# A change to a kernel

A Trainium2 kernel in Tile. Each change is traced through the code before it is run; then its result is given, and at the end why.

## The inputs

From the reference program:

~~~python
D_MODEL = 1024
BATCH = 1
SEQ = 512
DEPTH = 2
N_MIXERS = 3
BLOCK = 128
ROPE_THETA = 500000.0
ROPE_FRAC = 4
EPS = 1e-6
NEG_INF = -1e30
A_HEADS = 8
A_QK_DIM = 128
A_ROPE_DIM = A_QK_DIM // ROPE_FRAC
A_NOPE_DIM = A_QK_DIM - A_ROPE_DIM
A_V_DIM = 128
A_KV_RANK = 256
IDX_HEADS = 16
IDX_DIM = 64
TOPK_MAX = 256
B_HEADS = 16
B_KV_HEADS = 4
B_HEAD_DIM = 64
B_WINDOW = 128
C_HEADS = 8
C_HEAD_DIM = 128
C_BRANCHES = ((128, 1), (512, 4), (2048, 16))
MEM_LEN = 256
MEM_HEADS = 4
MEM_HEAD_DIM = 64
MEM_WIDTH = MEM_HEADS * MEM_HEAD_DIM
D_FF = 2816
CONV_WIDTH = 3
MIX_WIDTH = 1024
OUT_IN = MIX_WIDTH + MEM_WIDTH
A_SPLITS = (A_HEADS * A_QK_DIM, A_KV_RANK, A_ROPE_DIM, IDX_HEADS * IDX_DIM, IDX_DIM, IDX_HEADS, MEM_WIDTH)
B_SPLITS = (B_HEADS * B_HEAD_DIM, B_KV_HEADS * B_HEAD_DIM, B_KV_HEADS * B_HEAD_DIM, MEM_WIDTH)
C_SPLITS = (C_HEADS * C_HEAD_DIM, C_HEADS * C_HEAD_DIM, C_HEADS * C_HEAD_DIM, MEM_WIDTH)
N_A = len(range(0, DEPTH, N_MIXERS))
EXPAND = 2
def setup_inputs(seed=0):
    out = dict(first_inputs(seed))
    for name, value in second_inputs(seed + 1).items():
        if name != "x":
            out[name + "_2"] = value
    return out
def setup_inputs(seed=0):
    import zlib
    import numpy as np
    out = dict(_drawn_inputs(seed))
    spreads = {}
    factors = {'g_mem': 8.0,
     'a_kv_norm': 6.797,
     'b_sinks': 5.94,
     'f_conv_b': 2.875,
     'a_norm_2': 5.295,
     'kv_norm_2': 64.0,
     'cmp_pos_k_2': 58.858,
     'cmp_pos_v_2': 30.176,
     'b_norm_2': 64.0,
     'final_norm_2': 29.799,
     'g_ffn': 3.87}
    for name, (base, spread) in spreads.items():
        noise = np.random.default_rng([zlib.crc32(name.encode()), seed]).standard_normal(out[name].shape)
        drawn = base * np.exp(spread * noise) if base else spread * noise
        out[name] = __import__('jax').numpy.asarray(drawn.astype(out[name].dtype))
    for name, factor in factors.items():
        out[name] = (out[name] * factor).astype(out[name].dtype)
    return out
~~~

## The kernel

This version passes the check below. Parts that the changes do not touch are left out, as marked.

~~~python
from contextlib import ExitStack, contextmanager
import numpy as np
import concourse.bass as bass
import concourse.tile as tile
from concourse import mybir
from concourse._compat import with_exitstack
F32 = mybir.dt.float32
FR = mybir.dt.float32r
I32 = mybir.dt.int32
AF = mybir.ActivationFunctionType
ALU = mybir.AluOpType
AX = mybir.AxisListType
PSUM = bass.MemoryType.PSUM
S = 512
# ... lines 15 to 29 left out
):
    _COLS[_name] = (_n, _w)
    _n += _w
NPAR = _n
ROW_OFF = [0, 128, 384, 768]
PT_OFF = [0, 512, 1024, 896]
WAIT = object()
LOADED = object()
class Queue:
    def __init__(self, kern):
        self.kern = kern
# ... lines 41 to 48 stand in the diff
            task[2] = 1
            return self.advance(task)
# ... lines 51 to 57 stand in the diff
    def step(self):
        for task in list(self.sides):
            try:
                self.advance(task)
            except StopIteration:
                self.sides.remove(task)
        for n, task in enumerate(self.tasks[:2]):
            try:
                if self.advance(task) is not WAIT:
                    self.ahead()
                    return True
            except StopIteration:
                self.tasks.pop(n)
                return True
        return False
    def fill(self, n):
        while n > 0 and self.tasks and self.step():
            n -= 1
    def until(self, name):
        n = 0
        while any(t[1] == name for t in self.tasks + self.sides):
            n = 0 if self.step() else n + 1
            assert n < 100
    def drain(self):
        n = 0
        while self.tasks or self.sides:
            n = 0 if self.step() else n + 1
            assert n < 100
def run(gen):
    for _ in gen:
        pass
def pipeline(heads, skew, queue, fill):
    n = len(heads)
    for i in range(-skew, n):
# ... lines 92 to 97 left out
        queue.fill(fill)
# ... lines 99 to 103 left out
class Kern:
    def __init__(self, ctx, tc, d, out, npg=51):
# ... lines 106 to 110 left out
        self.whp = pool("wh", 3)
        self.wlp = pool("wl", 3)
        self.smp = pool("sm", 24)
        self.ps_mm = pool("ps_mm", 2, space=PSUM)
        self.ps_s = pool("ps_s", 2, space=PSUM)
        self.ps_t = pool("ps_t", 2, space=PSUM)
        self.ps_o = pool("ps_o", 2, space=PSUM)
        self.wn = self.bn = 0
        self.wlive, self.wmax = 0, 3
# ... lines 120 to 132 left out
    def ysplit(self, src):
        hl = []
        for _ in range(2):
            hl.append(self.yp.tile([128, S], FR, tag="y", name="y") if self.yfree else self.page(FR))
# ... lines 137 to 139 left out
    def page(self, dt=F32):
        return self.pgp.tile([128, S], dt, tag="pg", name="pg")
    def sm(self, n, dt=F32):
        t = self.smp.tile([128, 16], dt, tag="sm", name="sm")
        return t[:, 0:n]
    def mmt(self):
        return self.ps_mm.tile([128, S], F32, tag="mm", name="mm")
    def anyb(self):
        self.bn += 1
        return (self.mmt, self.tt, self.ot)[self.bn % 3]()
    def st(self):
        return self.ps_s.tile([128, S], F32, tag="s", name="s")
    def tt(self):
        return self.ps_t.tile([128, S], F32, tag="t", name="t")
    def ot(self):
        return self.ps_o.tile([128, S], F32, tag="o", name="o")
# ... lines 156 to 158 left out
    def split(self, src, hi, lo, he="A", le="V"):
        nc = self.nc
        if he == "A":
            nc.scalar.copy(out=hi, in_=src)
# ... lines 163 to 166 left out
    def mul(self, out, a, b, e="V"):
        (self.nc.vector if e == "V" else self.nc.gpsimd).tensor_tensor(out=out, in0=a, in1=b, op=ALU.mult)
    def add(self, out, a, b, e="V"):
        (self.nc.vector if e == "V" else self.nc.gpsimd).tensor_tensor(out=out, in0=a, in1=b, op=ALU.add)
    def mm(self, out, lhsT, rhs, start, stop):
        self.nc.tensor.matmul(out=out, lhsT=lhsT, rhs=rhs, start=start, stop=stop)
    def mm3(self, out, lh, ll, rh, rl, start, stop):
        self.mm(out, lh, rh, start, False)
        self.mm(out, lh, rl, False, False)
        self.mm(out, ll, rh, False, stop)
    def wload(self, dram, c0, cn):
        nc = self.nc
        raw = self.wrp.tile([128, 1024], F32, tag="wr", name="wr")
        nc.sync.dma_start(out=raw[:, 0:cn], in_=dram[:, c0:c0 + cn])
        hi = self.whp.tile([128, 1024], FR, tag="wh", name="wh")
        lo = self.wlp.tile([128, 1024], FR, tag="wl", name="wl")
        self.wn += 1
        dve = self.lo_dve and self.wn % self.lo_dve == 0
        self.split(raw[:, 0:cn], hi[:, 0:cn], lo[:, 0:cn], "A", "V" if dve else "P")
        return hi, lo
    def proj(self, *args, **kw):
        run(self.proj_g(*args, **kw))
    def proj_g(self, ps, dram, rhs, M=128, chunk=8, K=None, first=0):
        K = (K or len(rhs)) - first
        n = -(-K // chunk)
        per = -(-K // n)
        ws = []
        def load():
            c0 = per * len(ws)
            ws.append(self.wload(dram, (first + c0) * M, (min(K, c0 + per) - c0) * M))
            self.wlive += 1
        for k in range(K):
            if k // per == len(ws):
                load()
                if k == 0:
                    yield LOADED
            while first + k >= len(rhs):
                yield WAIT
            wh, wl = ws[k // per]
            rh, rl = rhs[first + k]
            sl = slice((k % per) * M, (k % per + 1) * M)
            self.mm3(ps, wh[:, sl], wl[:, sl], rh, rl, k == 0, k == K - 1)
            if k % per == 2 and len(ws) < n and self.wlive < self.wmax:
                load()
            if k % per == per - 1 or k == K - 1:
                self.wlive -= 1
            yield
    def setup(self):
# ... lines 215 to 217 left out
        self.ident = const.tile([128, 128], F32, name="ident")
        nc.gpsimd.memset(self.ident, 1.0)
        nc.gpsimd.affine_select(out=self.ident, in_=self.ident, pattern=[[1, 128]], compare_op=ALU.is_equal,
                                fill=0.0, base=0, channel_multiplier=-1)
# ... lines 222 to 227 left out
        nc.gpsimd.affine_select(out=self.cmask[:, 384:512], in_=self.cmask[:, 384:512], pattern=[[-1, 128]],
                                compare_op=ALU.is_ge, fill=NEG, base=0, channel_multiplier=1)
        self.bmask = const.tile([128, 256], F32, name="bmask")
        nc.gpsimd.memset(self.bmask, 0.0)
        nc.gpsimd.affine_select(out=self.bmask, in_=self.bmask, pattern=[[-1, 256]],
                                compare_op=ALU.is_ge, fill=NEG, base=128, channel_multiplier=1)
        nc.gpsimd.affine_select(out=self.bmask, in_=self.bmask, pattern=[[1, 256]],
                                compare_op=ALU.is_ge, fill=NEG, base=-1, channel_multiplier=-1)
        self.kmask = const.tile([128, 4, 32], F32, name="kmask")
        nc.gpsimd.memset(self.kmask, 0.0)
        nc.gpsimd.affine_select(out=self.kmask, in_=self.kmask, pattern=[[128, 4], [-16, 32]],
                                compare_op=ALU.is_ge, fill=NEG, base=-31, channel_multiplier=1)
    def rope_angles(self, pos, both):
# ... lines 241 to 250 left out
        nc.vector.tensor_scalar(out=ang, in0=posf, scalar1=self.col("inv"), scalar2=None, op0=ALU.mult)
        yield
        for shift in (0.25, 0.0):
            k = self.page()
            nc.vector.tensor_scalar(out=k, in0=ang, scalar1=float(np.float32(1 / twopi)), scalar2=shift,
                                    op0=ALU.mult, op1=ALU.add)
# ... lines 257 to 260 left out
            for n, c in enumerate((c1, c2, c3)):
                nc.vector.scalar_tensor_tensor(out=r, in0=k, scalar=-c, in1=r if n else ang, op0=ALU.mult, op1=ALU.add)
# ... lines 263 to 266 left out
            both.append(r)
            yield
    def rope_sin(self, both):
        for r in both:
            self.nc.scalar.activation(out=r, in_=r, func=AF.Sin)
        self.nc.vector.tensor_scalar(out=both[1], in0=both[1], scalar1=self.col("sgn"), scalar2=None, op0=ALU.mult)
        return both
    def scaled_rows(self, cs, rb, r0, r1, e):
# ... lines 275 to 278 left out
        nc.scalar.copy(out=r[0][n0:n1], in_=rb[n0:n1])
        for o, t in zip(r, cs):
            self.mul(o[r0:r1], t[r0:r1], rb[r0:r1], e)
        return r
    def sq_add(self, acc, src, g=None, last=False):
        nc = self.nc
        sq = self.page()
        kw = {} if g is None else {"scale": g}
# ... lines 287 to 291 left out
    def ms_col(self, acc, nblk, scale, eps=EPS):
        nc = self.nc
        ps = self.st()
# ... lines 295 to 298 left out
        ms = self.sm(nblk)
        nc.vector.tensor_scalar(out=ms, in0=ps[:, 0:2 * nblk].rearrange("p (i two) -> p i two", two=2)[:, :, 0],
                                scalar1=scale, scalar2=eps, op0=ALU.mult, op1=ALU.add)
        return ms
    def rsqrt(self, ms):
        n = ms.shape[-1]
        rc = self.sm(n)
        self.nc.gpsimd.tensor_tensor(out=rc, in0=ms, in1=self.mhalf[:, 0:n], op=ALU.pow)
        return rc
    def bcast(self, rc):
        nc = self.nc
        n = rc.shape[-1]
        dg = self.page()
        dv = dg[:, 0:128 * n].rearrange("p (i t) -> p i t", i=n)
        self.mul(dv, self.ident[:, None, :].to_broadcast([128, n, 128]), rc.unsqueeze(2).to_broadcast([128, n, 128]))
        ps = self.st()
        self.mm(ps[:, 0:128 * n], self.ones, dg[:, 0:128 * n], True, True)
        rb = self.page()
        nc.scalar.copy(out=rb[:, 0:128 * n], in_=ps[:, 0:128 * n])
        return rb
    def stats(self, acc, nblk=4, scale=1.0 / D):
        rc = self.rsqrt(self.ms_col(acc, nblk, scale))
        return rc, self.bcast(rc)
    def stats_g(self, acc, n1, n2, nblk, scale, done):
        for _ in range(n1):
            yield WAIT
        rc = self.rsqrt(self.ms_col(acc, nblk, scale))
        for _ in range(n2):
            yield WAIT
        done(rc, self.bcast(rc))
    def norm_g(self, acc, r):
        yield from self.stats_g(acc, 0, 1, 4, 1.0 / D, lambda *a: r.extend(a))
    def opening(self, gens, stats, at=(10, 16)):
# ... lines 332 to 340 left out
    def gsplit(self, x, gname, k):
# ... lines 342 to 344 left out
        nc.scalar.activation(out=hi, in_=x, func=AF.Copy, scale=g)
        nc.vector.scalar_tensor_tensor(out=lo, in0=x, scalar=g, in1=hi.bitcast(F32), op0=ALU.mult, op1=ALU.subtract)
        return hi, lo
    def scaled(self, cs, rb, e="V"):
        r = []
        for t in cs:
            p = self.page()
            self.mul(p, t, rb, e)
            r.append(p)
        return r
    def rope(self, ps, cs, masks=(SWAP8,)):
        nc = self.nc
        C, Sn = cs
# ... lines 358 to 366 left out
    def stack2(self, q, le="V"):
# ... lines 368 to 370 left out
        nc.scalar.copy(out=s0[0:64], in_=q[0:64])
        nc.scalar.copy(out=s1[64:128], in_=q[64:128])
# ... lines 373 to 375 left out
    def rep_split(self, k, r0, hi, lo, le="V"):
# ... lines 377 to 379 left out
        nc.scalar.copy(out=hi[r0:r0 + 64], in_=src)
        nc.scalar.copy(out=hi[o:o + 64], in_=src)
# ... lines 382 to 384 left out
    def score64(self, ps, qs, blk, kh, kl):
        t = slice(128 * blk, 128 * blk + 128)
        self.mm(ps, qs[:, t], kh, True, False)
        self.mm(ps, qs[:, t], kl, False, True)
    def normalise(self, row, r4, segs, e):
        nc = self.nc
        for i, (o, n) in enumerate(segs):
# ... lines 392 to 394 left out
            else:
                nc.vector.tensor_scalar(out=row[:, o:o + n], in0=row[:, o:o + n], scalar1=r, scalar2=None, op0=ALU.mult)
    def transpose_rows(self, row, banks):
# ... lines 398 to 400 left out
        at = 0
        for blocks in banks:
            ps = self.tt()
            for b, o in enumerate(blocks):
                nc.tensor.transpose(out=ps[:, 128 * b:128 * b + 128], in_=row[:, o:o + 128], identity=self.ident)
# ... lines 406 to 412 left out
    def causal_head(self, score, masks, scale, values, gate=None):
        nc = self.nc
        st = {}
        def scores():
            row = st["row"] = self.rowp.tile([128, 1280], F32, tag="row", name="row")
            m4, l4 = self.sm(4), self.sm(4)
            for i in range(4):
# ... lines 420 to 422 left out
                nc.vector.tensor_tensor_reduce(
                    out=row[:, ROW_OFF[i]:ROW_OFF[i] + n], in0=ps[:, 0:n], in1=masks[i], scale=1.0, scalar=-3e38,
                    op0=ALU.add, op1=ALU.max, accum_out=m4[:, i:i + 1])
            nm = self.sm(4)
            nc.vector.tensor_scalar(out=nm, in0=m4, scalar1=-scale, scalar2=None, op0=ALU.mult)
            for i in range(4):
                seg = row[:, ROW_OFF[i]:ROW_OFF[i] + 128 * (i + 1)]
                nc.scalar.activation(out=seg, in_=seg, func=AF.Exp, scale=scale, bias=nm[:, i:i + 1],
                                     accum_out=l4[:, i:i + 1])
            st["l4"] = l4
        def finish():
            row, l4, r4 = st["row"], st["l4"], self.sm(4)
            nc.vector.tensor_scalar(out=r4, in0=l4, scalar1=1e-30, scalar2=None, op0=ALU.max)
            nc.vector.reciprocal(out=r4, in_=r4)
            if gate is not None:
                self.mul(r4, r4, gate)
            self.normalise(row, r4, [(ROW_OFF[i], 128 * (i + 1)) for i in range(4)], "P")
        def transpose():
            st["t"] = self.transpose_rows(st["row"], self.CAUSAL_BANKS)
# ... lines 442 to 447 left out
    def causal_blocks(self, vs, th, tl):
# ... lines 449 to 452 left out
        self.nc.scalar.copy(out=tmp[0:64], in_=o[64:128])
# ... lines 454 to 471 left out
        hl = []
# ... lines 473 to 485 left out
    def mem_kv(self, layer, done, each):
# ... lines 487 to 498 left out
        vs = [self.page(FR) for _ in range(2)]
        chunks = [self.wload(self.d["w_mem_v"][layer], 1024 * c, 1024) for c in range(2)]
        self.wlive += 2
        yield LOADED
        for b in range(2):
            ps = self.anyb()
            t = slice(128 * b, 128 * b + 128)
            for kk in range(8):
                wh, wl = chunks[kk // 4]
                xh, xl = self.mem_hl[kk]
                w = slice(256 * (kk % 4), 256 * (kk % 4) + 256)
                self.mm3(ps[:, 0:256], xh[:, t], xl[:, t], wh[:, w], wl[:, w], kk == 0, kk == 7)
                if kk == 7:
                    self.wlive -= 1
                yield
            v = vs[b].rearrange("p (h two d) -> p h two d", h=4, two=2)
            src = ps[:, 0:256].rearrange("p (h d) -> p h d", h=4)
            rc = self.mem_rc[:, b:b + 1]
            nc.scalar.activation(out=v[:, :, 0, :], in_=src, func=AF.Copy, scale=rc)
            nc.vector.scalar_tensor_tensor(out=v[:, :, 1, :], in0=src, scalar=rc, in1=v[:, :, 0, :].bitcast(F32),
                                           op0=ALU.mult, op1=ALU.subtract)
            each()
        done(kh, kl, vs)
    def mem_heads(self, qm, kv, out):
        nc = self.nc
        scale = 64 ** -0.5
        kh, kl, vs = kv
        ops = {}
        def head(h):
            t, a = divmod(h, 2)
            sl = slice(256 * a, 256 * a + 256)
            st = {}
            def scores():
                row = st["row"] = self.rowp.tile([128, 1280], F32, tag="row", name="row")
                m4, nm = self.sm(4), self.sm(4)
                l4 = st["l4"] = self.sm(4)
                for b in range(2):
# ... lines 536 to 540 left out
                    nc.vector.tensor_scalar(out=nm[:, 2 * b:2 * b + 2], in0=m4[:, 2 * b:2 * b + 2], scalar1=-scale,
                                            scalar2=None, op0=ALU.mult)
                    for c in range(2):
                        i = 2 * b + c
                        nc.scalar.activation(out=row[:, 256 * i:256 * i + 256], in_=ps[:, 256 * c:256 * c + 256],
                                             func=AF.Exp, scale=scale, bias=nm[:, i:i + 1], accum_out=l4[:, i:i + 1])
            def finish():
                r4 = self.sm(4)
                nc.vector.reciprocal(out=r4, in_=st["l4"])
                self.normalise(st["row"], r4, [(256 * i, 256) for i in range(4)], "P")
            def transpose():
                st["t"] = self.transpose_rows(st["row"], [[256 * i + 128 * j for i in range(4)] for j in range(2)])
            def values():
                th, tl = st["t"]
                o = self.ot()
                self.pv64(o, [(vs[j].rearrange("p (h d) -> p h d", h=4)[:, h, :], th[:, 512 * j:512 * j + 512],
# ... lines 557 to 560 left out
                if a == 1:
                    out.append(self.fsplit(ops[t]))
            return Head(scores, finish, transpose, values)
        return [head(h) for h in range(4)]
    def out_proj(self, queue, dram, rhs, K, x, gname=None, g2=None, cut=0):
        r = {"x": [], "hl": [], "acc": None, "acc2": None}
        part = {}
        def early(m):
            xm = x(m)
            ps = self.mmt()
            yield from self.proj_g(ps, dram[m], rhs, K=cut)
            part[m] = self.page()
            self.add(part[m], ps, xm)
        def task(m):
            xm = part[m] if cut else x(m)
            ps = self.mmt()
            yield from self.proj_g(ps, dram[m], rhs, K=K, first=cut)
            xn = self.page()
            self.add(xn, ps, xm)
            r["x"].append(xn)
            if gname is not None:
                r["hl"].append(self.gsplit(xn, gname, m))
# ... lines 583 to 591 left out
    def mixer_a(self, x, g, pos, put, out_g):
        nc, d = self.nc, self.d
        scale = 128 ** -0.5
        w = d["a_w_in"]
        hl, accs = [], [None, None]
        def first_task(t, bank):
            ps = pst[t] = bank()
            yield from self.proj_g(ps, w[t], hl, K=8)
        banks = [self.mmt, self.tt, self.ot, self.tt, self.ot, self.mmt, self.tt, self.ot, self.mmt]
        queue = Queue(self)
# ... lines 602 to 606 left out
        for m in range(8):
            xm = xs[m]
            hl.append(self.gsplit(xm, g, m))
# ... lines 610 to 631 left out
        rc, rb = norm
# ... lines 633 to 644 left out
        wt = self.tt()
        for i in range(4):
            nc.tensor.transpose(out=wt[:, 128 * i:128 * i + 128], in_=kt[:, 128 * i:128 * i + 128], identity=self.ident)
        widx = self.const.tile([128, 4, 16], F32, name="widx")
        nc.vector.tensor_scalar(out=widx, in0=wt.rearrange("p (i c) -> p i c", i=4)[:, :, 80:96],
                                scalar1=float(np.float32(1024 ** -0.5)), scalar2=None, op0=ALU.mult)
        accs = [None] + [self.page() for _ in range(3)]
        def indexer(h):
            t, a = divmod(h, 2)
            for i in range(1, 4):
# ... lines 655 to 660 left out
                if h == 0:
                    nc.vector.tensor_scalar(out=accs[i][:, 0:n], in0=r[:, 0:n], scalar1=wc, scalar2=None, op0=ALU.mult)
                else:
                    nc.vector.scalar_tensor_tensor(out=accs[i][:, 0:n], in0=r[:, 0:n], scalar=wc, in1=accs[i][:, 0:n],
                                                   op0=ALU.mult, op1=ALU.add)
# ... lines 666 to 672 left out
        def rounds(n):
            for _ in range(min(n, left[0])):
                for i in range(1, 4):
                    m8 = self.sm(8)
# ... lines 677 to 680 left out
                if not left[0]:
                    for i in range(1, 4):
                        a = accs[i][:, 0:128 * (i + 1)]
                        nc.vector.tensor_scalar(out=a, in0=a, scalar1=TAKEN, scalar2=NEG, op0=ALU.not_equal, op1=ALU.mult)
        craw, cacc, kvm, chl = [], [], [], []
        def c_task(t):
            ps = self.anyb()
            for n, p in enumerate(self.proj_g(ps, w[17 + t], hl)):
# ... lines 689 to 693 left out
            craw.append(c)
            cacc.append(self.sq_add(None, c))
            if t == 1:
                queue.aside(self.stats_g(cacc, 4, 16, 4, 1.0 / 256, c_norm), "c")
                queue.aside(self.mem_norm(), "mn")
        def c_norm(rc, crb):
            for t in range(2):
                cn = self.page()
                nc.vector.scalar_tensor_tensor(out=cn, in0=craw[t], scalar=self.col("a_kv_norm", t), in1=crb, op0=ALU.mult, op1=ALU.mult)
                chl.append(self.fsplit(cn))
        qm, qa, kk, vh = [], {}, {}, {}
        def qm_task(t):
            ps = self.anyb()
            yield from self.proj_g(ps, w[19 + t], hl)
# ... lines 708 to 710 left out
            qm.append(self.stack2(q))
        def q_task(t):
            ps = self.anyb()
            yield from self.proj_g(ps, w[9 + t], hl)
            rounds(1)
            qa[t] = self.fsplit(self.rope(ps, cs32, (SWAP16,)), "P")
        def v_task(hg):
            wh, wl = self.wload(d["a_w_uv"], 1024 * hg, 1024)
            self.wlive += 1
            yield LOADED
            for b in range(4):
                ps = self.anyb()
                t = slice(128 * b, 128 * b + 128)
                for k in range(2):
                    c = slice(512 * k, 512 * k + 512)
                    self.mm3(ps, chl[k][0][:, t], chl[k][1][:, t], wh[:, c], wl[:, c], k == 0, k == 1)
                    yield
                vh[hg, b] = self.fsplit(ps)
            self.wlive -= 1
        def k_task(hg):
            ukh, ukl = self.wload(d["a_w_uk"], 768 * hg, 768)
            self.wlive += 1
            yield LOADED
            for hh in range(4):
                h = 4 * hg + hh
                ps = self.mmt()
                for k in range(2):
                    c = slice((2 * hh + k) * 96, (2 * hh + k) * 96 + 96)
                    self.mm3(ps[0:96], ukh[:, c], ukl[:, c], chl[k][0], chl[k][1], k == 0, k == 1)
# ... lines 740 to 745 left out
            self.wlive -= 1
# ... lines 747 to 756 left out
        queue.until(3)
# ... lines 758 to 760 left out
        for t in range(8):
            indexer(2 * t)
            rotate(t + 2)
            if t < 4:
                queue.until(t + 4)
            else:
                queue.fill(8)
            indexer(2 * t + 1)
            stack(t + 2)
        for i in range(1, 4):
            sl = accs[i][:, 128 * i:128 * i + 128]
            nc.gpsimd.affine_select(out=sl, in_=sl, pattern=[[-1, 128]], compare_op=ALU.is_ge, fill=FILL, base=0,
# ... lines 773 to 776 left out
        def head(h):
            hg, hh = divmod(h, 4)
            def score(sp, i, n):
                while h not in kk:
                    assert queue.step()
                t = slice(128 * i, 128 * i + 128)
# ... lines 783 to 787 left out
            def values(th, tl):
                o = self.ot()
                c = slice(128 * hh, 128 * hh + 128)
                for j in range(4):
                    q = slice(PT_OFF[j], PT_OFF[j] + 512 - 128 * j)
                    v = vh[hg, j]
                    self.mm3(o[:, 128 * j:512], v[0][:, c], v[1][:, c], th[:, q], tl[:, q], j == 0, j == 3)
                rhs.append(self.fsplit(o))
            return self.causal_head(score, masks, scale, values)
        queue.until("v")
# ... lines 798 to 801 left out
        queue.fill(4)
        pipeline(self.mem_heads(qm, kvm, rhs) + [head(h) for h in range(8)], 3, queue, 5.3)
        queue.drain()
        return res
    def mixer_b(self, x, hl, stats, cs16, kv1, out_g):
        nc, d = self.nc, self.d
        scale = 64 ** -0.5
# ... lines 809 to 812 left out
        self.opening([self.proj_g(pss[t], w[8 + t], hl) for t in range(2)], stats(norm), (8, 13))
        rc, rb = norm
        cs16 = self.scaled_rows(cs16, rb, 0, 96, "V")
        vs = []
        queue = Queue(self)
        qm, qb, rhs = [], {}, []
        def qm_task(t):
            ps = self.anyb()
            yield from self.proj_g(ps, w[10 + t], hl)
            q = self.page()
            self.mul(q, ps, rb)
            qm.append(self.stack2(q))
        def k_rope(t):
            k = self.rope(pss[t], cs16)
            for a in range(2):
                h, l = self.page(FR), self.page(FR)
                self.rep_split(k, 64 * a, h, l)
                kh.append(h)
                kl.append(l)
        def q_task(t):
            ps = self.anyb() if t < 2 else self.mmt()
            yield from self.proj_g(ps, w[t], hl)
            qb[t] = self.stack2(self.rope(ps, cs16), "P")
        ops = {}
        def head(h):
            t, a = divmod(h, 2)
# ... lines 839 to 843 left out
            def scores():
# ... lines 845 to 847 left out
                m4, nm = self.sm(4), self.sm(4)
                l4, e4 = st["l"] = self.sm(4), self.sm(4)
                for i in range(4):
# ... lines 851 to 854 left out
                    nc.vector.tensor_tensor_reduce(
                        out=row[:, off[i]:off[i] + n], in0=sp[:, 0:n], in1=self.bmask[:, 256 - n:256], scale=1.0, scalar=-3e38,
                        op0=ALU.add, op1=ALU.max, accum_out=m4[:, i:i + 1])
                nc.vector.tensor_scalar(out=nm, in0=m4, scalar1=scale, scalar2=sink, op0=ALU.mult, op1=ALU.max)
                nc.vector.tensor_scalar(out=nm, in0=nm, scalar1=-1.0, scalar2=None, op0=ALU.mult)
                nc.scalar.activation(out=e4, in_=nm, func=AF.Exp, bias=sink)
                for i in range(4):
                    seg = row[:, off[i]:off[i] + width[i]]
                    nc.scalar.activation(out=seg, in_=seg, func=AF.Exp, scale=scale, bias=nm[:, i:i + 1], accum_out=l4[:, i:i + 1])
            def finish():
                l4, e4 = st["l"]
                r4 = self.sm(4)
# ... lines 867 to 869 left out
            def transpose():
                blk = lambda j, i: off[i] + (0 if i == 0 else 128 * (j - i + 1))
                st["t"] = self.transpose_rows(st["row"], [[blk(0, 0), blk(0, 1), blk(2, 2), blk(2, 3)],
                                                          [blk(1, 1), blk(1, 2), blk(3, 3)]])
            def values():
                th, tl = st["t"]
                o = self.ot()
                v = lambda j: vs[j].rearrange("p (g d) -> p g d", g=4)[:, g, :]
                self.pv64(o, [(v(j), th[:, at:at + n], tl[:, at:at + n], 128 * j, n)
                              for j, at, n in ((0, 0, 256), (2, 256, 256), (1, 512, 256), (3, 768, 128))], True, True)
                if a == 0:
                    ops[t] = self.page()
                self.o_add(ops[t][64 * a:64 * a + 64], o)
                if a == 1:
                    rhs.append(self.fsplit(ops[t]))
            return Head(scores, finish, transpose, values)
        for t in range(2):
            queue.add(qm_task(t), "qm")
# ... lines 888 to 894 stand in the diff
        queue.until("q0")
        queue.until("q1")
        res = self.out_proj(queue, d["b_w_out"], rhs, 10, x, out_g, cut=6)
        pipeline(self.mem_heads(qm, kv1, rhs) + [head(h) for h in range(16)], 3, queue, 5)
        queue.drain()
        return res
    def nat_v(self, dram, hl, rc, ng, outs):
        nc = self.nc
        N = 64 * ng
        per = 1024 // N
        chunks = [self.wload(dram, 1024 * c, 1024) for c in range(8 // per)]
        self.wlive += len(chunks)
        yield LOADED
        for b in range(4):
            ps = self.anyb()
            t = slice(128 * b, 128 * b + 128)
            for k in range(8):
                wh, wl = chunks[k // per]
                c = slice(N * (k % per), N * (k % per) + N)
                self.mm3(ps[:, 0:N], hl[k][0][:, t], hl[k][1][:, t], wh[:, c], wl[:, c], k == 0, k == 7)
                yield
            vp = self.page(FR)
            v = vp.rearrange("p (g two d) -> p g two d", g=ng, two=2)
            src = ps[:, 0:N].rearrange("p (g d) -> p g d", g=ng)
            r = rc[:, b:b + 1]
            nc.scalar.activation(out=v[:, :, 0, :], in_=src, func=AF.Copy, scale=r)
            nc.vector.scalar_tensor_tensor(out=v[:, :, 1, :], in0=src, scalar=r, in1=v[:, :, 0, :].bitcast(F32),
                                           op0=ALU.mult, op1=ALU.subtract)
            outs.append(vp)
        self.wlive -= len(chunks)
    def conv3(self, dst, src, w, e="V"):
        nc = self.nc
        nc.vector.scalar_tensor_tensor(out=dst[:, 1:S], in0=src[:, 0:S - 1], scalar=w(1), in1=dst[:, 1:S], op0=ALU.mult, op1=ALU.add)
        nc.vector.scalar_tensor_tensor(out=dst[:, 2:S], in0=src[:, 0:S - 2], scalar=w(0), in1=dst[:, 2:S], op0=ALU.mult, op1=ALU.add)
    def ffn(self, layer, x, hl, stats, out_g, g2=None):
# ... lines 930 to 934 left out
        self.opening([self.proj_g(pss[n], w[t], hl) for n, t in enumerate((0, 22, 1))], stats(norm))
        rb = norm[1]
        for j in range(22):
# ... lines 938 to 944 left out
            nc.vector.tensor_scalar(out=t, in0=a, scalar1=cw(2), scalar2=self.col(f"fcb{layer}", j), op0=ALU.mult, op1=ALU.add)
# ... lines 946 to 951 left out
            y.append(self.ysplit(t))
        queue = Queue(self)
        res = self.out_proj(queue, d["f_w_down"][layer], y, 22, x, out_g, g2=g2)
        queue.drain()
        return res
    def short_conv(self, x, hl, stats, out_g):
# ... lines 958 to 962 left out
        self.opening([self.proj_g(pss[n], w[t], hl) for n, t in enumerate((16, 32, 48, 0))], stats(norm))
        rb, rb2 = norm
        for j in range(16):
# ... lines 966 to 975 left out
            nc.vector.tensor_scalar(out=t, in0=c, scalar1=cw(2), scalar2=None, op0=ALU.mult)
# ... lines 977 to 987 left out
            y.append(self.ysplit(t))
        queue = Queue(self)
        res = self.out_proj(queue, d["s_w_out"], y, 16, x, out_g)
        queue.drain()
        return res
    def windows(self, r, a_ps, rb):
        nc = self.nc
        nc.vector.memset(r[:, :, 511:544], 0.0)
        for a in range(2):
            p = slice(64 * a, 64 * a + 64)
            self.mul(r[0:64, a, 0:512], a_ps[p], rb[p])
            self.mul(r[64:128, a, 0:511], a_ps[p, 1:512], rb[p, 1:512])
    def blocks(self, name, r):
        pos = self.col("pos_" + name, 0, 16)
        blk = []
        for pa in range(4):
            f = self.page()
            for t in range(2):
                out = f.rearrange("p (a g n) -> p g a n", a=4, g=4)[:, 2 * t:2 * t + 2]
                for a in range(2):
                    v = r[t][:, a, 8 * pa:8 * pa + 512].rearrange("p (n s) -> p s n", s=16)[:, 0:8:2, :]
                    self.add(out[:, a], v, pos[:, 4 * pa:4 * pa + 4].unsqueeze(2).to_broadcast([128, 4, 32]))
            blk.append(self.fsplit(f))
# ... lines 1011 to 1031 stand in the diff
    def nsa(self, x_at, hl, hb, stats, cs16, out_g):
        nc, d = self.nc, self.d
        scale = 64 ** -0.5
        w = d["w_kv"]
        kch = self.nsap.tile([128, 4, 64], FR, name="kch")
        kcl = self.nsap.tile([128, 4, 64], FR, name="kcl")
        for t in (kch, kcl):
            nc.vector.memset(t.bitcast(F32), 0.0)
        vc = self.nsap.tile([64, 2, 4, 128], FR, name="vc")
        nc.vector.memset(vc.bitcast(F32), 0.0)
        queue = Queue(self)
        ks = [([], []), ([], [])]
        vs = [[], []]
        norm, wk, wv, hid = [], [], [], {"k": [], "v": []}
        def windows_task(t, r):
            ps = self.anyb()
            yield from self.proj_g(ps, w[t], hl)
            self.windows(r[t % 2], ps, rb)
            if t == 3:
                blk["v"].extend(self.blocks("v", wv))
        def key_task(b, t):
            ps = self.anyb()
            yield from self.proj_g(ps, w[4 + 2 * b + t], hl)
            k = self.rope(ps, scs)
            kh, kl = ks[b]
            for a in range(2):
                h, l = self.page(FR), self.page(FR)
                self.rep_split(k, 64 * a, h, l)
                kh.append(h)
                kl.append(l)
        def key_out():
            hs = []
            for m in range(2):
                hh, hlo = self.page(FR), self.page(FR)
                self.split(hid["k"][m][:, 0:128], hh[:, 0:128], hlo[:, 0:128])
                hs.append((hh, hlo))
            wh, wl = self.wload(d["cmp_w2_k"], 0, 256)
            yield LOADED
            for _ in range(6):
                yield WAIT
            ps = self.anyb()
            for m in range(2):
                c = slice(128 * m, 128 * m + 128)
                self.mm3(ps[:, 0:128], wh[:, c], wl[:, c], hs[m][0][:, 0:128], hs[m][1][:, 0:128], m == 0, m == 1)
            for a in range(2):
                p = slice(64 * a, 64 * a + 64)
                src = ps[p, 0:128].rearrange("p (g n) -> p g n", g=4)
                self.split(src, kch[p, :, 32 * a:32 * a + 32], kcl[p, :, 32 * a:32 * a + 32])
        def value_out():
            hr = []
            for m in range(2):
                hh, hlo = self.page(FR), self.page(FR)
                src = hid["v"][m][:, 0:128].rearrange("p (g n) -> p g n", g=4).unsqueeze(2).to_broadcast([128, 4, 2, 32])
                o4 = lambda t: t[:, 0:256].rearrange("p (g r n) -> p g r n", g=4, r=2)
                nc.vector.tensor_copy(out=o4(hh), in_=src)
                nc.vector.tensor_tensor(out=o4(hlo), in0=src, in1=o4(hh.bitcast(F32)), op=ALU.subtract)
                hr.append((hh, hlo))
            wh, wl = self.wload(d["cmp_w2_v"], 0, 128)
            yield LOADED
            for _ in range(6):
                yield WAIT
            ps = self.anyb()
            for g in range(4):
                for m in range(2):
                    c = slice(64 * g, 64 * g + 64)
                    self.mm3(ps[0:64, 64 * g:64 * g + 64], hr[m][0][:, c], hr[m][1][:, c], wh[:, 64 * m:64 * m + 64],
                             wl[:, 64 * m:64 * m + 64], m == 0, m == 1)
            for a in range(2):
                p = slice(32 * a, 32 * a + 32)
                self.split(ps[p, 0:256].rearrange("p (g d) -> p g d", g=4), vc[p, a, :, 0:64], vc[p, a, :, 64:128])
        with self.tc.tile_pool(name="cmp", bufs=2) as cmpp:
            for r in (wk, wv):
                r += [cmpp.tile([128, 2, 544], F32, tag="cr", name="cr") for _ in range(2)]
            pss = [self.anyb() for _ in range(2)]
            self.opening([self.proj_g(pss[t], w[t], hl) for t in range(2)], stats(norm), (8, 13))
            rc, rb = norm
            scs = self.scaled(cs16, rb, "P")
            blk = {"v": []}
            for t in range(2, 4):
                queue.add(windows_task(t, wv), "w")
            for t in range(2):
# ... lines 1113 to 1150 stand in the diff
                ps = self.mmt()
                yield from self.proj_g(ps, w[t], hl)
                qf = self.page()
                self.mul(qf, ps, rb)
                u = self.fsplit(qf, "P")
                sh = self.page()
                nc.vector.stream_shuffle(out=sh, in_=qf, mask=SWAP8)
                self.mul(sh, sh, cs16[1])
                qr = self.page()
                self.mul(qr, qf, cs16[0])
                self.add(qr, qr, sh)
                qs[t] = u, self.stack2(qr)
            def z_task(t):
                ps = self.mmt()
                yield from self.proj_g(ps, w[8 + t], hl)
# ... lines 1166 to 1168 left out
                nc.scalar.activation(out=th, in_=z, func=AF.Tanh, scale=0.5)
                nc.vector.scalar_tensor_tensor(out=z, in0=th, scalar=1.0, in1=z, op0=ALU.add, op1=ALU.mult)
                zs[t] = z
            def cmp_pair(t):
                g = t // 2
                st = {}
                def scores():
# ... lines 1176 to 1179 left out
                    for i in range(4):
                        ti = slice(128 * i, 128 * i + 128)
                        self.mm3(sp[:, 64 * i:64 * i + 64], uh[:, ti], ul[:, ti], kch[:, g, :], kcl[:, g, :], True, True)
# ... lines 1183 to 1186 left out
                    m8, l8 = self.sm(8), self.sm(8)
# ... lines 1188 to 1191 left out
                    nc.scalar.activation(out=e[:, 0:256], in_=e[:, 0:256], func=AF.Exp, scale=scale)
                    st["l8"] = l8
                def finish():
# ... lines 1195 to 1200 left out
                    self.mul(lv, lv, gate.rearrange("p (h b) i -> p b i h", b=3)[:, 0, :, 2 * t:2 * t + 2])
                    self.mul(e8, e8, l8.unsqueeze(2).to_broadcast([128, 8, 32]))
                def transpose():
                    e = st["e"]
                    tp = self.tt()
                    for i in range(4):
                        nc.tensor.transpose(out=tp[0:64, 128 * i:128 * i + 128], in_=e[:, 64 * i:64 * i + 64], identity=self.ident)
                    ch, cl = self.page(FR), self.page(FR)
                    self.split(tp[0:64], ch[0:64], cl[0:64])
                    os_[t] = ch, cl
                return Head(scores, finish, transpose, lambda: None)
            def branch(h, br):
                t, a = divmod(h, 2)
# ... lines 1214 to 1217 left out
                def values(th, tl):
                    if br == 0:
                        o = ops[h] = self.ot()
                        ch, cl = os_[t]
                        self.mm(o, vc[:, a, g, :], ch[0:64], True, False)
                        self.mm(o, vc[:, a, g, :], cl[0:64], False, False)
                    o = ops[h]
                    v = [vs[br][j].rearrange("p (g d) -> p g d", g=4)[:, g, :] for j in range(4)]
                    self.pv64(o, self.causal_blocks(v, th, tl), False, br == 1)
                    if br == 1:
                        if a == 0:
                            ops["y", t] = self.page()
                        op = ops["y", t]
                        self.o_add(op[64 * a:64 * a + 64], o)
                        if a == 1:
                            while t not in zs:
                                assert queue.step()
# ... lines 1235 to 1241 stand in the diff
                    queue.add(z_task(t - 1), "z")
# ... lines 1243 to 1249 stand in the diff
            return res
@with_exitstack
def model(ctx, tc, d, out, upto=None):
    nc = tc.nc
    K = Kern(ctx, tc, d, out)
    dram = ctx.enter_context(tc.tile_pool(name="dram", bufs=1, space=bass.MemoryType.DRAM))
    got = {}
    def put(name, pages):
        t = dram.tile([128, len(pages), S], F32, name=name)
        for n, p in enumerate(pages):
# ... lines 1260 to 1277 left out
        x, hl, acc = three(K.mixer_a(x_in, "g_mix0", pos, put, "g_ffn0"))
# ... lines 1279 to 1283 left out
        x, hl, acc = three(K.ffn(0, x, hl, lambda r, a=acc: K.norm_g(a, r), "g_mix1"))
# ... lines 1285 to 1289 left out
        x, hl, acc = three(K.mixer_b(x, hl, lambda r, a=acc: K.norm_g(a, r), [tabs(0), tabs(1)], (kv1[0:2], kv1[2:4], kv1[4:6]), "g_ffn1"))
# ... lines 1291 to 1297 left out
    x, hl, acc, acc2 = (res[k] for k in ("x", "hl", "acc", "acc2"))
    x3 = []
    def stats4(r):
# ... lines 1301 to 1313 left out
        for m in range(8):
            p = K.page()
            nc.scalar.activation(out=p, in_=x[m], func=AF.Copy, scale=K.col("g_final", m))
            K.mul(p, p, rb1, "P")
            x3.append(p)
        x3[:] = [put("x3", x3)]
    with K.more_pages(22):
        x, hl, acc = three(K.short_conv(lambda m: x3[0](m), hl, stats4, "kv_norm"))
# ... lines 1322 to 1324 left out
    with K.attention():
        cs = [K.page(), K.page()]
        for n in range(2):
            nc.sync.dma_start(out=cs[n], in_=d["rope2"][n])
        x, _, acc = three(K.nsa(back, hl, lambda: [K.gsplit(back(m), "b_norm", m) for m in range(8)],
                               lambda r, a=acc: K.norm_g(a, r), cs, None))
# ... lines 1331 to 1333 left out
    for m in range(8):
        p = K.page()
        nc.scalar.activation(out=p, in_=x[m], func=AF.Copy, scale=K.col("final_norm", m))
        xg.append(p)
# ... lines 1338 to 1354 left out
def _arrays(i):
# ... lines 1356 to 1414 left out
    d["b_w_v"] = _mov(v)
# ... lines 1416 to 1424 left out
    d["w_kv_v"] = np.stack([_mov(kv[:, 3]), _mov(kv[:, 5])])
# ... lines 1426 to 1432 left out
    d["n_w_gate"] = _stat(w[:, 1024:1072], 48)[0]
    d["n_w_out"] = _stat(i["b_w_out_2"][0])
    return d
def kernel(**inputs):
    import concourse.bacc as _bacc
    from concourse.bass_utils import run_bass_kernel_spmd as _run
# ... lines 1439 to 1446 left out
~~~

## The check

Each version is built for the chip and then run in the instruction-level simulator with its race detector on. The run must end, and the outputs must be finite and agree with the reference within bounds. A version can fail by a data race, a semaphore race, a deadlock, NaN or inf, wrong values, a read of memory that it has not written, or a refusal by the build. The simulator fills memory that was never written with NaN and refuses most reads of bytes that still belong to an earlier tile. Tile gives a tile its slot at its first write; tiles of one tag take their slots in the order in which the code first writes them, while other ready work may be reordered; a deadlock over slots is found when the kernel is built.

## Change 1, to the kernel above

~~~diff
--- before.py
+++ after.py
@@ -41,8 +41,8 @@
         self.tasks, self.sides = [], []
     def aside(self, gen, name=None):
         self.sides.append([gen, name, 0])
-    def add(self, gen, name=None):
-        self.tasks.append([gen, name, 0])
+    def add(self, gen, name=None, need=1):
+        self.tasks.append([gen, name, 0, need])
     def advance(self, task):
         r = next(task[0])
         if r is LOADED:
@@ -51,7 +51,7 @@
         task[2] += 1
         return r
     def ahead(self):
-        if len(self.tasks) > 1 and self.tasks[0][2] > 3 and not self.tasks[1][2] and self.kern.wlive < self.kern.wmax:
+        if len(self.tasks) > 1 and self.tasks[0][2] > 3 and not self.tasks[1][2] and self.kern.wlive + self.tasks[1][3] <= self.kern.wmax:
             self.tasks[1][2] = 1
             r = next(self.tasks[1][0])
             assert r is LOADED or r is WAIT
@@ -888,7 +888,7 @@
         k_rope(0)
         queue.fill(8)
         k_rope(1)
-        queue.add(self.nat_v(d["b_w_v"], hl, rc, 4, vs), "v")
+        queue.add(self.nat_v(d["b_w_v"], hl, rc, 4, vs), "v", 2)
         for t in range(8):
             queue.add(q_task(t), "q%d" % t)
         queue.until("v")
@@ -1011,21 +1011,30 @@
         return blk
     def hidden(self, name, blk, hid):
         nc = self.nc
+        ws = []
+        def load():
+            m, c = divmod(len(ws), 2)
+            ws.append(self.wload(self.d["cmp_w1_" + name][m], 1024 * c, 1024))
+            self.wlive += 1
         for m in range(2):
             ps = self.anyb()
-            for c in range(2):
-                wh, wl = self.wload(self.d["cmp_w1_" + name][m], 1024 * c, 1024)
-                self.wlive += 1
-                if m == 0 and c == 0:
+            for a in range(16):
+                n = 2 * m + a // 8
+                if n == len(ws):
+                    load()
+                if m == 0 and a == 0:
                     yield LOADED
-                for k in range(8):
-                    a = 8 * c + k
-                    bh, bl = blk[a // 4]
-                    cs = slice(128 * (a % 4), 128 * (a % 4) + 128)
-                    self.mm3(ps[:, 0:128], wh[:, 128 * k:128 * k + 128], wl[:, 128 * k:128 * k + 128], bh[:, cs], bl[:, cs], a == 0, a == 15)
-                    if k % 2:
-                        yield
-                self.wlive -= 1
+                wh, wl = ws[n]
+                bh, bl = blk[a // 4]
+                cs = slice(128 * (a % 4), 128 * (a % 4) + 128)
+                k = slice(128 * (a % 8), 128 * (a % 8) + 128)
+                self.mm3(ps[:, 0:128], wh[:, k], wl[:, k], bh[:, cs], bl[:, cs], a == 0, a == 15)
+                if a % 8 == 7:
+                    self.wlive -= 1
+                elif a % 8 > 2 and len(ws) == n + 1 and n < 3 and self.wlive < self.wmax:
+                    load()
+                if a % 2:
+                    yield
             hg = self.page()
             nc.scalar.activation(out=hg[:, 0:128], in_=ps[:, 0:128], func=AF.Gelu_apprx_tanh)
             hid.append(hg)
@@ -1113,38 +1122,25 @@
                 self.windows(wk[t], pss[t], rb)
             queue.fill(6)
             blk["k"] = self.blocks("k", wk)
-            for t in range(2):
-                queue.add(key_task(0, t))
-            queue.add(self.hidden("k", blk["k"], hid["k"]), "hk")
-            for t in range(2):
-                queue.add(key_task(1, t))
+            for b in range(2):
+                for t in range(2):
+                    queue.add(key_task(b, t), "k")
+            queue.until("w")
+            queue.aside(self.hidden("k", blk["k"], hid["k"]), "hk")
             queue.until("hk")
-            queue.add(key_out(), "kc")
-            queue.until("w")
-            queue.add(self.hidden("v", blk["v"], hid["v"]), "hv")
-            queue.add(self.nat_v(d["w_kv_v"][0], hl, rc, 4, vs[0]), "v")
-            queue.add(self.nat_v(d["w_kv_v"][1], hl, rc, 4, vs[1]), "v")
+            queue.aside(key_out(), "kc")
+            queue.until("k")
+            queue.aside(self.hidden("v", blk["v"], hid["v"]), "hv")
+            for b in range(2):
+                queue.add(self.nat_v(d["w_kv_v"][b], hl, rc, 4, vs[b]), "v", 2)
+            queue.until("kc")
             queue.until("hv")
-            queue.add(value_out(), "vc")
+            queue.aside(value_out(), "vc")
             queue.until("v")
             hl = hb()
         with self.more_pages(3):
             w = d["n_w_in"]
             ps = self.anyb()
-            gates = self.proj_g(ps[0:48], d["n_w_gate"], hl, M=48)
-            queue.add(gates)
-            queue.drain()
-            gf = self.page()
-            nc.scalar.copy(out=gf[0:48], in_=ps[0:48])
-            gp = self.tt()
-            for i in range(4):
-                nc.tensor.transpose(out=gp[:, 48 * i:48 * i + 48], in_=gf[0:48, 128 * i:128 * i + 128], identity=self.ident[0:48, 0:48])
-            hrc = self.sm(4)
-            nc.vector.tensor_scalar(out=hrc, in0=rc, scalar1=0.5, scalar2=None, op0=ALU.mult)
-            gate = self.nsap.tile([128, 48, 4], F32, name="gate")
-            for i in range(4):
-                nc.scalar.activation(out=gate[:, :, i], in_=gp[:, 48 * i:48 * i + 48], func=AF.Tanh, scale=hrc[:, i:i + 1])
-            nc.vector.tensor_scalar(out=gate, in0=gate, scalar1=0.25, scalar2=0.25, op0=ALU.mult, op1=ALU.add)
             masks = [self.cmask[:, 384 - 128 * i:512] for i in range(4)]
             y, qs, zs, ops, os_ = [], {}, {}, {}, {}
             def q_task(t):
@@ -1235,7 +1231,13 @@
                             self.mul(op, op, zs[t])
                             y.append(self.ysplit(op))
                 return self.causal_head(score, masks, scale, values, gate[:, 3 * h + 1 + br, :])
+            def gate_task():
+                yield from self.proj_g(ps[0:48], d["n_w_gate"], hl, M=48)
+                nc.scalar.copy(out=gf[0:48], in_=ps[0:48])
+            gf = self.page()
+            gate = self.nsap.tile([128, 48, 4], F32, name="gate")
             heads = []
+            queue.add(gate_task(), "g")
             for t in range(8):
                 queue.add(q_task(t), "q")
                 if t:
@@ -1243,7 +1245,18 @@
                 heads.append(cmp_pair(t))
                 heads += [branch(2 * t + a, br) for a in range(2) for br in range(2)]
             queue.add(z_task(7), "z")
-            queue.fill(16)
+            queue.until("g")
+            queue.until("vc")
+            queue.fill(6)
+            gp = self.tt()
+            for i in range(4):
+                nc.tensor.transpose(out=gp[:, 48 * i:48 * i + 48], in_=gf[0:48, 128 * i:128 * i + 128], identity=self.ident[0:48, 0:48])
+            hrc = self.sm(4)
+            nc.vector.tensor_scalar(out=hrc, in0=rc, scalar1=0.5, scalar2=None, op0=ALU.mult)
+            for i in range(4):
+                nc.scalar.activation(out=gate[:, :, i], in_=gp[:, 48 * i:48 * i + 48], func=AF.Tanh, scale=hrc[:, i:i + 1])
+            nc.vector.tensor_scalar(out=gate, in0=gate, scalar1=0.25, scalar2=0.25, op0=ALU.mult, op1=ALU.add)
+            queue.fill(10)
             res = self.out_proj(queue, d["n_w_out"], y, 8, x_at, out_g, cut=4)
             pipeline(heads, 3, queue, 3.7)
             queue.drain()
~~~

### Trace

1. The diff, hunk by hunk.
 - `Queue.add` gains `need=1` as a fourth list element, and `ahead` tests `wlive + need <= wmax` (3).
 - `mixer_b` passes need 2 for `nat_v`.
 - `hidden` becomes one loop over `a` with a `load()` that may run ahead. It touches tags `wr`, `wh`, `wl`, one `anyb` PSUM bank per `m`, and `wlive`.
 - `nsa` moves `hidden`, `key_out` and `value_out` to `aside`. The four key tasks take the name "k", and `nat_v` takes need 2.
 - The gate projection becomes `gate_task`. The `gate` tile and page `gf` are created earlier than their writes, and transposes and tanh come after `until("g")`, `until("vc")`, `fill(6)`.

2. List shapes. Does any code index `[3]` on a three-element list? Only `ahead` reads `[3]`, on `self.tasks[1]`, and every entry of `tasks` comes from `add`. `sides` entries keep three elements, and `advance` uses `[0]` and `[2]`. For need 1, `wlive + 1 <= 3` equals `wlive < 3`. In `mixer_b` the test only becomes stricter, and a `nat_v` not started ahead loads at the head. Closed.

3. `hidden` indices. `n = 2*m + a//8`.
 - First trip: m=0, a=0, n=0, `len(ws)` 0, so `load()` takes divmod(0,2)=(0,0), columns 0 to 1023.
 - Middle: a=8, n=1 needs (0,1), which is column 1024, as before.
 - m=1, a=0: n=2 gives (1,0). Last: a=15, n=3 gives (1,1).
 - `k` is `128*(a%8)`, matching the old inner k. The start and stop flags are still a==0 and a==15, and `blk[a//4]` is unchanged.
 - The early load needs `len(ws) == n+1`, so it never skips a chunk, and `n < 3` stops it at four.
 - Each chunk is released once, at `a % 8 == 7`.
 The values agree with the old loop.

4. Does the accumulation group of `hidden`, now interleaved with another projection, lose its partial sum? The Trainium skill's PSUM page says a first matmul clears bits over its own 2 KiB bank. Each `anyb` tile is [128, 512] F32, a full bank, so the interleaved key task works in another bank. A pool tag has two slots and `anyb` cycles three tags, so a held tile's tag is not asked for again until the third further call, and that call can take the other slot. In the eight steps per `m` there are one or two. Closed.

5. Weight slots during "hk". `until("w")` ends with key task 0 possibly preloaded, so `wlive` is 1. Side `hidden` loads chunk 0: 2. At a=3 it may load chunk 1: 3. `ahead` is then refused. Key 0 at k=7 drops `wlive`, and key 1 may be loaded: 3. When `hidden` must force a load, it has just released its own chunk at a%8==7, and two key tasks hold at most 2, so the total is 3. A load is emitted only with at most two tiles that still have unissued readers. No slot cycle here.

6. `key_out` calls `wload` without raising `wlive`. Can a fourth live tile arise? `hidden` yields 16 times and ends in step 17. A key task takes 8 advances and a pop, so key 1 emits its last matmul about step 17. `key_out` loads at step 18, has its sixth `WAIT` at step 23 and reads the weights at step 24. Meanwhile key 2 is live and key 3 may be loaded ahead at about step 21: two counted plus one, which is three. There is no further task in the queue before `until("k")` returns, since `nat_v` is added later. Closed by the position of `queue.until("k")`.

7. Weight slots during "hv". `hidden` loads one tile, then `nat_v` 0 loads two: `wlive` 3. At a=3 to 6 the test `wlive < wmax` refuses. At a=7 it becomes 2, and `ahead` for `nat_v` 1 needs 2+2 <= 3, which is false. At a=8 the forced load restores 3. With the old test `ahead` would have admitted a two-tile load here; need 2 prevents it.
 `value_out` then loads one uncounted tile beside `nat_v` 0's two: three. It starts about step 18 and finishes about step 24, while `nat_v` 0 has 32 yields and releases at about step 33. `nat_v` 1 loads its two after that. Closed.

8. Data order for the sides. `hidden("v", blk["v"])` evaluates its list after `until("w")`, and `windows_task` 3 extends it before its pop. `key_out` reads `hid["k"]` after `until("hk")`; `value_out` reads `hid["v"]` after `until("hv")`. The `kch`, `kcl` and `vc` writes are emitted before `pipeline`, through `until("kc")` and `until("vc")`, so the code order that Tile tracks holds producer before consumer.

9. Rebinding. `w = d["n_w_in"]` and `hl = hb()` change names that the closures `windows_task` and `key_task` read late. All "w" and "k" tasks have been popped by then, and `nat_v` got `hl` as an argument. The `cmp` pool closes after both `blocks` calls have read `wk` and `wv`. Closed.

10. Page pressure, by live tiles near the peaks. With `hl` 16, `cs16` 2, `rb` 1, `scs` 2 and `blk["v"]` 8, the old last key ropes ran with 12 key pages, two `hid` pages and the new ones. The old `key_out` ran with 16 key pages and six of its own. Now `key_out` overlaps key 2 with about 8 key pages, and ends before key 2's rope. During "hv" the extra is about two `vp` pages and two `hid` pages, against six for the old `key_out` at the same level. The estimate does not exceed the earlier peak.

11. Gate path. `gate` is only sliced in `branch()` when heads are built, and it is assigned before that loop. `gate_task` reads `ps`, `gf`, `hl`: `ps` is the `nsa` local from `self.anyb()`, since inner functions bind their own `ps`. The copy to `gf[0:48]` runs when the generator resumes after the last yield, before its pop, so `until("g")` puts it ahead of the four transposes. `gp` is filled in 192 columns and exactly those are read. `gate` is written for i=0..3 over all [128, 48], then the affine step, all before `pipeline`, the first place that its readers are emitted. `rc` is held in one of 24 `sm` slots as before.

12. Does moving the gate add a PSUM or page cycle? `gate_task` writes `ps` before any q task writes its `mmt`, and the evacuation follows within the same task. `fill(6)` advances q 0 without completing its 9 steps, so `gf` is one extra page while q 0 has allocated no pages yet. `fill(10)` completes the former 16. The read of `qs[t]` in `cmp_pair` lies in lines left out, but the amount of fill is no smaller.

13. Forecast: no fault found. The riskiest new access is the uncounted weight tile of `key_out` and `value_out` running beside counted tasks. It stays at three slots because no key task follows key 3 before `until("k")`, and because need 2 holds back `nat_v` 1. Residual risk lies in the page pool size. The version is expected to pass.

Verdict before the run: it passes the check (chance of passing: 83 in 100).

### Result

The version passed the check.

## Why change 1 passed

A near version deadlocked:

~~~text
DeadlockException: Deadlock detected!
Tile wh_14386 (needed by I-14388, InstTensorCopy from kernel.py::162) is waiting for a slot of tag 'wh' (without tag= or offset=, a tile's tag is its name) of pool 'wh' (bufs=3); all of that tag's slots are held by wh_14337, wh_14343, wh_14380.
Tile wr_14481 (needed by I-14482, InstDMACopy from kernel.py::180) is waiting for a slot of tag 'wr' (without tag= or offset=, a tile's tag is its name) of pool 'wr' (bufs=3); all of that tag's slots are held by wr_14384, wr_14390, wr_14435.
[cut]
~~~

From that version to this one:

~~~diff
--- before.py
+++ after.py
@@ -42,6 +42,6 @@
     def aside(self, gen, name=None):
         self.sides.append([gen, name, 0])
-    def add(self, gen, name=None):
-        self.tasks.append([gen, name, 0])
+    def add(self, gen, name=None, need=1):
+        self.tasks.append([gen, name, 0, need])
     def advance(self, task):
         r = next(task[0])
@@ -52,5 +52,5 @@
         return r
     def ahead(self):
-        if len(self.tasks) > 1 and self.tasks[0][2] > 3 and not self.tasks[1][2] and self.kern.wlive < self.kern.wmax:
+        if len(self.tasks) > 1 and self.tasks[0][2] > 3 and not self.tasks[1][2] and self.kern.wlive + self.tasks[1][3] <= self.kern.wmax:
             self.tasks[1][2] = 1
             r = next(self.tasks[1][0])
@@ -889,5 +889,5 @@
         queue.fill(8)
         k_rope(1)
-        queue.add(self.nat_v(d["b_w_v"], hl, rc, 4, vs), "v")
+        queue.add(self.nat_v(d["b_w_v"], hl, rc, 4, vs), "v", 2)
         for t in range(8):
             queue.add(q_task(t), "q%d" % t)
@@ -1133,5 +1133,5 @@
             queue.aside(self.hidden("v", blk["v"], hid["v"]), "hv")
             for b in range(2):
-                queue.add(self.nat_v(d["w_kv_v"][b], hl, rc, 4, vs[b]), "v")
+                queue.add(self.nat_v(d["w_kv_v"][b], hl, rc, 4, vs[b]), "v", 2)
             queue.until("kc")
             queue.until("hv")
~~~

The likeliest break was weight slots in the "hv" phase, where the side `hidden` interleaves with `nat_v`. `hidden` holds one tile and `nat_v` 0 two, so `wlive` is 3. At a=7 `hidden` releases and `wlive` is 2. Now `self.kern.wlive + self.tasks[1][3] <= self.kern.wmax` is 2+2 <= 3, false, so the next load written is `hidden`'s chunk for a=8, which takes the free slot.

The near version tested `wlive < wmax`, 2 < 3. Counting ids, wh_14337 and wh_14343 are likely `nat_v` 0's pair, wh_14380 and wh_14386 `nat_v` 1's. `hidden`'s raw wr_14390 comes next, and its `wh` queues behind wh_14386. wh_14386 waits for `nat_v` 0's slots. `hidden`'s next matmuls need the queued chunk. Tile may issue `nat_v` 0's ready matmuls before them, but `hidden`'s `hg` page is written before `nat_v` 0's first `vp` page, and first writes of tag `pg` keep code order, so no bank of `nat_v` 0 is evacuated. By the count of `anyb` calls, its last block shares its tag with its second block and with `hidden`'s open bank, which hold both slots, so it cannot start and its weight tiles stay held. The cycle closes. wr_14435 and wr_14481 fit `hidden`'s last two chunks, piling up behind.

The kernel before change 1 had the loose test too, but there `hidden` was a queue task finished ahead of `nat_v`; no late-loaded matmul stood between `nat_v` 0's, so its slots came free. The deciding rule, first writes per tag in code order, is the check's; the message shows the held slots.

On a chip. No chip run of this version is shown, and a pass in the simulator leaves that open.

The trace in hindsight. The forecast was right. Step 7 decided it: it found 2+2 <= 3 false at a=7, and that the old test would admit a two-tile load there; the near run shows that load deadlocking. Steps 5 and 6 reach the right total: three tiles at most, with `key_out` reading at step 24 while keys 2 and 3 hold two. Step 5 places key 1's load too late: `hidden`'s release at a=7 already brings `wlive` to 2, and `ahead` admits key 1 in that same step, before key 0 reaches k=7; the total is still three.

Step 10 is false in "six of its own": `key_out` allocates four pages, two per `m` for two `m`; six counts the two `hid` pages as well. That step also rested on an estimate; the pass settles that pages suffice. Step 12 left the read of `qs[t]` to left-out lines; the pass settles that as well.

To carry over. When weight-loading work is moved to run beside queued tasks, check that every load-ahead test counts all the tiles its task takes at once, and that no load still needed by earlier-finishing work is written after a load that must wait for that work.
